# A change to a kernel

A Trainium2 kernel in raw Bass. Each change is traced through the code before it is run; then its result is given, and at the end why.

## The inputs

From the reference program:

~~~python
D_MODEL = 1024
BATCH = 1
SEQ = 1024
DEPTH = 1
CHUNK = 64
MAX_STREAM_CHUNKS = 64
POOL_WINDOWS = (2, 4, 8, 16)
POOL_GROUPS = len(POOL_WINDOWS)
D_POOL = D_MODEL // 2
POOL_GW = D_POOL // POOL_GROUPS
D_CONV = D_MODEL // 2
CONV_WIDTH = 31
N_HEADS = 8
QK_NOPE = 64
QK_ROPE = 32
V_HEAD = 64
Q_LORA = 384
KV_LORA = 256
ROPE_THETA = 10000.0
Q_BLOCK = 128
N_BRANCH = 3
OFF_CONV = D_POOL
OFF_Q = OFF_CONV + 2 * D_CONV
OFF_KV = OFF_Q + Q_LORA
OFF_KR = OFF_KV + KV_LORA
OFF_GATE = OFF_KR + QK_ROPE
D_IN = OFF_GATE + N_BRANCH * D_MODEL
IN_SPLITS = (OFF_CONV, OFF_Q, OFF_KV, OFF_KR, OFF_GATE)
N_EXPERTS = 16
N_GROUPS = 4
EXPERTS_PER_GROUP = N_EXPERTS // N_GROUPS
TOPK_GROUPS = 1
TOP_K = 2
D_EXPERT = 512
MOE_BLOCK = 128
D_PLE = 256
DEEPNORM_ALPHA = (2 * DEPTH) ** 0.25
DEEPNORM_BETA = (8 * DEPTH) ** -0.25
LN_EPS = 1e-5
RMS_EPS = 1e-6
CTX_LEN = 256
GRID_W = 64
ATTN_HEADS = 4
ATTN_HEAD_DIM = 64
ATTN_V_DIM = 2 * ATTN_HEAD_DIM
ATTN_V_W = ATTN_HEADS * ATTN_V_DIM
def setup_inputs(seed=0):
    out = dict(first_inputs(seed))
    for name, value in second_inputs(seed + 1).items():
        if name != "x":
            out[name + "_2"] = value
    return out
def setup_inputs(seed=0):
    import zlib
    import numpy as np
    out = dict(_drawn_inputs(seed))
    spreads = {}
    factors = {'conv_ln_b': 2.713,
     'q_norm_g': 3.519,
     'kv_norm_g': 3.328,
     'norm_post_ffn_2': 4.045,
     'lambda_q2_2': 5.23,
     'lambda_k2_2': 3.92,
     'subln_g_2': 2.773}
    for name, (base, spread) in spreads.items():
        noise = np.random.default_rng([zlib.crc32(name.encode()), seed]).standard_normal(out[name].shape)
        drawn = base * np.exp(spread * noise) if base else spread * noise
        out[name] = jnp.asarray(drawn.astype(out[name].dtype))
    for name, factor in factors.items():
        out[name] = (out[name] * factor).astype(out[name].dtype)
    return out
~~~

## The kernel

This version passes the check below. Parts that the changes do not touch are left out, as marked.

~~~python
from contextlib import ExitStack
import numpy as np
import concourse.bass as bass
from concourse import mybir
F32 = mybir.dt.float32
I32 = mybir.dt.int32
F32R = mybir.dt.float32r
ALU = mybir.AluOpType
ACT = mybir.ActivationFunctionType
AX = mybir.AxisListType.X
P = 128
S = 1024
D = 1024
NT = S // P
ND = D // P
HALF = 512
# ... lines 17 to 19 left out
NH1, NOPE, ROPE, VH = 8, 64, 32, 64
QD = NOPE + ROPE
TAPS = 31
PADZ = 32
PADU = 16
WINDOWS = (2, 4, 8, 16)
NE, NG, EPG = 16, 4, 4
# ... lines 27 to 34 left out
NDN = 4
GATE_W = 3 * ND * P
LAM_INIT = 0.8 - 0.6
BIG = 1e30
COLS = {}
def _columns():
    at = 0
# ... lines 42 to 55 left out
BASE = 2560
UPPER = BASE + 20672
class Chain:
    def __init__(self, eng, sem, start=0):
        self.eng, self.sem, self.start, self.n = eng, sem, start, 0
    def did(self, ins):
        ins.then_inc(self.sem, 1)
        self.n += 1
    def wait(self):
        self.eng.wait_ge(self.sem, self.start + self.n)
    def step(self, ins):
        self.did(ins)
        self.wait()
class Core:
    def __init__(self, nc, ctx, ins, out):
        self.nc, self.ins, self.out = nc, ins, out
        self.regions = {}
        self.loaded = nc.alloc_semaphore("constants_loaded")
# ... lines 74 to 76 left out
        self.ps = ctx.enter_context(nc.psum_tensor("banks", [P, 8, HALF], F32))
    def open_upper(self, ctx, name, dt=F32, first=UPPER, end=ARENA):
        self.regions[first] = end, ctx.enter_context(self.nc.sbuf_tensor(name, [P, end - first], dt))
    def place(self, at, *shape, parts=P, dt=None):
        n = int(np.prod(shape))
        first, end, tensor = 0, UPPER, self.arena
        for x in self.regions:
            if first < x <= at:
                first, (end, tensor) = x, self.regions[x]
        assert at + n <= end, (at, shape)
        v = tensor[0:parts, at - first:at - first + n]
        if dt is not None:
            v = v.bitcast(dt)
        if len(shape) == 2:
            v = v.rearrange("p (a b) -> p a b", a=shape[0])
        elif len(shape) == 3:
            v = v.rearrange("p (a b c) -> p a b c", a=shape[0], b=shape[1])
        return v
    def col(self, name, a=0, b=None):
        at, n = COLS[name]
        return self.arena[:, at + a:at + (n if b is None else b)]
    def semaphore(self, name):
        sem = self.nc.alloc_semaphore(name)
        self.used.append(sem)
        return sem
# ... lines 102 to 129 left out
    got = core.loaded
# ... lines 131 to 152 left out
    for out, turn in ((sin_arg, 0.0), (cos_arg, 0.25)):
        chain.step(v.tensor_scalar(out, ang, float(1 / two_pi), turn, ALU.mult, ALU.add))
        chain.step(v.tensor_scalar(out, out, magic, magic, ALU.add, ALU.subtract))
    for out, turn, tmp in ((sin_arg, 0.0, pos_i.bitcast(F32)), (cos_arg, 0.25, pos_i.bitcast(F32))):
# ... lines 157 to 161 left out
def norm_and_modulation(core, x_at, xhat_dram, hT, at, mod_dram, trig_dram):
    nc, ps = core.nc, core.ps
    sem = lambda n: core.semaphore("n1_" + n)
    loaded = [sem(f"loaded{i}") for i in range(NT)]
    (w_loaded, stats, rstd_done, xhat_done, turned, taken, stored, steps, pool_steps, b_loaded, act_ready,
     done, mod_taken, mod_stored, pos_loaded, trig_args, trig) = map(
# ... lines 168 to 177 left out
    row = core.place(at, HALF)
    bias = core.place(at + HALF, HALF)
# ... lines 180 to 185 left out
    with nc.Block() as block:
# ... lines 187 to 247 left out
        def _(a):
# ... lines 249 to 254 left out
            for b in range(2):
# ... lines 256 to 258 left out
                for k in range(ND):
                    n = ND * b + k
                    a.wait_ge(turned, n + 1)
                    a.activation(hT[:, k, b * HALF:(b + 1) * HALF], ps[:, n % 6, :], ACT.Identity,
                                 bias=core.col("ln_in_b", k, k + 1),
                                 scale=core.col("ln_in_g", k, k + 1)).then_inc(taken, 1)
# ... lines 265 to 271 left out
class Taps:
    def __init__(self, v, core, m, tapped, made=None):
        self.v, self.core, self.z, self.acc, self.tapped = v, core, m["z"], m["acc"], tapped
        self.made = list(made or [0] * 4)
        self.base = list(self.made)
    def one(self, ch):
        v, core, k = self.v, self.core, self.made[ch]
        acc = self.acc[:, ch, :]
        src = self.z[:, ch, k + PADZ - TAPS + 1:k + PADZ - TAPS + 1 + S]
# ... lines 281 to 290 left out
        for _ in range(n):
# ... lines 292 to 299 left out
        for _ in range(SLOT):
# ... lines 301 to 303 left out
def first_projections(core, m):
    nc, ps, hT, u, z, acc, lat = core.nc, core.ps, m["hT"], m["u"], m["z"], m["acc"], m["lat"]
    sem = lambda n: core.semaphore("in_" + n)
    loaded, high_made, low_made, taken = ([sem(f"{n}{i}") for i in range(2)] for n in (
        "w", "high", "low", "taken"))
    done, cleared, h_high, h_low = map(sem, ("done", "cleared", "h_high", "h_low"))
# ... lines 310 to 312 left out
    at = m["split"]
# ... lines 314 to 318 left out
    with nc.Block() as block:
# ... lines 320 to 353 left out
        def _(a):
            def high(k):
                a.activation(rounded(hh[:, k, :]), hT[:, k, :], ACT.Copy).then_inc(h_high, 1)
            def split(i, j):
# ... lines 358 to 360 left out
                a.activation(rounded(fl(wh[j])), fl(w[j]), ACT.Copy).then_inc(high_made[j], 1)
# ... lines 362 to 375 left out
            def keep(i, dst, first, shift, more):
                for j in range(2):
                    a.wait_ge(done, i * 2 + j + 1)
                    core.waited(a)
                    for c in range(2):
                        at = shift + c * HALF
                        t = a.activation(dst[:, bass.ds(i * 2 + (j - 2 * first), 1), at:at + HALF],
                                         ps[:, 2 * j + c:2 * j + c + 1, :], ACT.Copy)
                    t.then_inc(taken[j], 1)
                    if more:
                        split(i + 1, j)
# ... lines 387 to 392 left out
        def _(v):
            def low(k):
                v.wait_ge(h_high, k + 1)
                v.tensor_tensor(rounded(hl[:, k, :]), hT[:, k, :], plain(hh[:, k, :]),
                                ALU.subtract).then_inc(h_low, 1)
            def split(i, j):
                v.wait_ge(high_made[j], i + 1)
                v.tensor_tensor(rounded(fl(wl[j])), fl(w[j]), plain(fl(wh[j])),
                                ALU.subtract).then_inc(low_made[j], 1)
# ... lines 402 to 424 left out
                for j in range(2):
                    if i + 1 < NPAIR:
                        split(i + 1, j)
                    taps.some(SLOT)
# ... lines 429 to 436 stand in the diff
        sp.dma_start(dst, src[bass.ds(h, 1)].rearrange("a r s -> (a r) s")).then_inc(got, 16)
    sp.dma_start(k[NOPE:QD], m["kr"]).then_inc(got, 16)
KSWAP, UQ, QSWAP, UKV, UV, POOLED, UNITS = 0, 1, 7, 9, 13, 17, 21
def evicted(n):
# ... lines 441 to 445 left out
def heads_and_branches(core, m):
    nc, ps, lat, u, acc, vt = core.nc, core.ps, m["lat"], m["u"], m["acc"], m["vt"]
    sem = lambda n: core.semaphore("hb_" + n)
# ... lines 449 to 451 left out
    (uq_loaded, ukv_loaded, pw_loaded, trig_loaded, rows_stored, squared, geared, summed, rooted, inverted, scaled,
     made, turned, levels, pooled, mixed, added, centred, squared_c, var_summed, var_rooted, var_inverted, normed,
     shaped, pool_steps) = map(sem, (
         "uq_loaded", "ukv_loaded", "pw_loaded", "trig_loaded", "rows_stored", "squared", "geared", "summed",
         "rooted", "inverted", "scaled", "made", "turned", "levels", "pooled", "mixed", "added", "centred",
         "squared_c", "var_summed", "var_rooted", "var_inverted", "normed", "shaped", "pool_steps"))
    at = m["free"]
    def take(*shape, parts=P):
        nonlocal at
        n = int(np.prod(shape))
        at += n
# ... lines 463 to 474 stand in the diff
    sent = [*range(UQ, UQ + 4), *range(UKV, UKV + 4)]
    for x, n in enumerate(sent):
        dest[n] = st[x % 2]
    bank = lambda n: 4 + 2 * (n % 2)
    first_taps = taps_made()
    def wait_evicted(eng, n):
        who, count = evicted(n)
        eng.wait_ge(out[who], count)
    with nc.Block() as block:
        @block.sync
        def _(sp):
            sp.dma_start(wuq, core.ins["w_uq_k"]).then_inc(uq_loaded, 16)
            for g in range(P // 16):
                here = slice(16 * g, 16 * g + 16)
                for dst, x in ((sin_t, 1 + g % 2), (cos_t, 0)):
                    sp.dma_start(dst[here].rearrange("f (b n) -> f b n", n=P),
                                 m["trig"][x].rearrange("(b f) n -> f b n", f=16)).then_inc(trig_loaded, 16)
# ... lines 492 to 500 left out
            sp.dma_start(m["kr"], lat[0:ROPE, 5, :]).then_inc(rows_stored, 16)
            store(4)
            store(5)
            for g in range(2):
                sp.wait_ge(turned, g + 2)
                sp.dma_start(m["qr"][g], qraw[g]).then_inc(rows_stored, 16)
            store(6)
            store(7)
            sp.wait_ge(made, POOLED)
            sp.wait_ge(rows_stored, 16 * 3)
# ... lines 511 to 519 stand in the diff
                b = bank(n)
                if n >= 2:
                    wait_evicted(pe, n - 2)
                for c in range(2):
# ... lines 524 to 527 left out
            def sums(b, tiles, ready, first):
                for k, rows in enumerate(tiles):
                    pe.wait_ge(ready, first + k + 1)
                    for c in range(2):
                        t = pe.matmul(ps[:, b + c, :], core.col("ones"), col(rows, c), start=(k == 0),
                                      stop=(k == len(tiles) - 1), skip_group_check=True)
                return t
            unit(KSWAP, 1, lambda k, c: core.col("swap")[0:ROPE, 0:ROPE],
                 lambda k, c: col(lat[0:ROPE, 5, :], c), ROPE)
            sums(0, sq[0:3], squared, 0).then_inc(summed, 1)
            sums(2, sq[3:5], squared, 3).then_inc(summed, 1)
# ... lines 539 to 555 left out
            sums(2, sqc, squared_c, 0).then_inc(var_summed, 1)
# ... lines 557 to 569 left out
        def _(a):
            def evict(n):
                src = ps[:, bank(n):bank(n) + 2, :]
# ... lines 573 to 586 left out
            def root(dst, b, n, eps, done):
                a.activation(halves(dst), ps[:, b:b + 2, :], ACT.Sqrt, bias=core.col(eps),
                             scale=1.0 / n).then_inc(done, 1)
# ... lines 590 to 605 left out
            for k in range(4):
                a.wait_ge(normed, k + 1)
                a.activation(acc[:, k, :], acc[:, k, :], ACT.Silu, bias=core.col("conv_ln_b", k, k + 1),
                             scale=core.col("conv_ln_g", k, k + 1)).then_inc(shaped, 1)
# ... lines 610 to 613 left out
        def _(v):
# ... lines 615 to 626 left out
            def invert(x, ready, count, done):
                v.wait_ge(ready, count)
                v.reciprocal(rs[x], rs[x]).then_inc(done, 1)
# ... lines 630 to 658 left out
            for k in range(4):
                v.wait_ge(centred, k + 1)
                v.tensor_tensor(acc[:, k, :], acc[:, k, :], rs[0], ALU.mult).then_inc(normed, 1)
        @block.gpsimd
        def _(g):
# ... lines 664 to 683 left out
            rope(lat[0:ROPE, 5, :], ksw, ROPE)
            for x in range(2):
                wait_evicted(g, QSWAP + x)
                rope(qraw[x], qsw[x], P)
def latent_attention(core, m):
# ... lines 689 to 720 stand in the diff
                g.tensor_copy(rounded(hh[:, x, :]), hT[:, x, :]).then_inc(h_high, 1)
                g.wait_ge(h_high, x + 1)
                g.tensor_tensor(rounded(hl[:, x, :]), hT[:, x, :], plain(hh[:, x, :]),
# ... lines 724 to 835 stand in the diff
    sem = lambda n: core.semaphore("mg_" + n)
    p_loaded, stored = ([sem(f"{n}{i}") for i in range(2)] for n in ("p", "stored"))
    g_loaded = m["wg_loaded"]
    high_made, low_made, gates_made, gated, made, used, ready, steps = map(sem, (
        "high", "low", "gates_made", "gated", "made", "used", "ready", "steps"))
    GW, PW, NU, NB = GATE_W, 12 * P + 4, 6, 3
    piece = lambda t, b: t[:, b * ND * P:(b + 1) * ND * P]
    hh, hl = m["hh"], m["hl"]
    at = m["split"]
    wh, wl = core.place(at, GW), core.place(at + GW, GW)
    at = m["free"]
# ... lines 847 to 849 left out
    wg = m["wg"]
    NSG = 4
    sg = [core.place(m["hT_at"] + 2 * GW + i * HALF, HALF) for i in range(NSG)]
    last = ND // 2 - 1
    with nc.Block() as block:
        @block.sync
        def _(sp):
# ... lines 857 to 863 stand in the diff
            def store(it, j):
# ... lines 865 to 871 stand in the diff
                    load(it + 1, j)
            store(last, 0)
            store(last, 1)
# ... lines 875 to 877 left out
        def _(pe):
            with pe.Fori(0, ND // 2) as it:
                for j in range(2):
                    n0 = it * (2 * NU) + j * NU
                    for n in range(NU):
                        c, b = n // 3, n % 3
                        if c == 0:
                            pe.wait_ge(low_made, it * (2 * NB) + j * NB + b + 1)
# ... lines 886 to 903 left out
        def _(a):
            def split(it, j):
                a.wait_ge(g_loaded[j], it * 16 + 16)
                for b in range(NB):
                    a.activation(rounded(piece(wh, b)), piece(wg[j], b), ACT.Copy).then_inc(high_made, 1)
            split(0, 0)
            def turn(it, j, nxt):
                n0 = it * (2 * NU) + j * NU
                a.wait_ge(p_loaded[j], it * 16 + 16)
                for n in range(NU):
                    b = n % 3
                    a.wait_ge(gates_made, n0 + n + 1)
                    a.wait_ge(used, n0 + n + 9)
                    a.activation(sg[(n + j * NU) % NSG], ps[:, n, :], ACT.Sigmoid,
                                 bias=wp[j][:, 12 * P + b:12 * P + b + 1]).then_inc(gated, 1)
                if nxt:
                    split(*nxt)
# ... lines 921 to 926 left out
        def _(v):
            v.sem_inc(used, 2 * NU)
            def split(it, j):
                for b in range(NB):
                    v.wait_ge(high_made, it * (2 * NB) + j * NB + b + 1)
                    v.tensor_tensor(rounded(piece(wl, b)), piece(wg[j], b), plain(piece(wh, b)),
                                    ALU.subtract).then_inc(low_made, 1)
            split(0, 0)
            def turn(ch, it, j, nxt):
# ... lines 936 to 967 left out
def flat2(ps, b):
    return ps[:, b:b + 2, :].rearrange("p a b -> p (a b)")
def output_and_norm(core, m):
    nc, ps = core.nc, core.ps
    sem = lambda n: core.semaphore("og_" + n)
# ... lines 973 to 979 left out
    at = m["low"]
# ... lines 981 to 985 left out
    at = m["st_at"]
    st, mv, rstd = core.place(at, 12), core.place(at + 12, 2), core.place(at + 16, 1)
    at = m["split"]
# ... lines 989 to 995 left out
    with nc.Block() as block:
# ... lines 997 to 1042 left out
        def _(pe):
# ... lines 1044 to 1056 left out
            def turn(n):
                pe.wait_ge(h_ready, n + 1)
                if n:
                    pe.wait_ge(moved, n)
                for k in range(ND):
                    t = pe.transpose(ps[:, 2 + k // 4, (k % 4) * P:(k % 4 + 1) * P],
                                     b[f"h{n % 2}"][:, k * P:(k + 1) * P], core.col("ident"))
                t.then_inc(turned, 1)
# ... lines 1065 to 1107 left out
        def _(v):
# ... lines 1109 to 1133 left out
            def keep(n):
                v.wait_ge(routed, n + 1)
                v.tensor_copy(m["logits"][:, n * NE:(n + 1) * NE], ps[:, 4, 0:NE]).then_inc(kept, 1)
# ... lines 1137 to 1160 left out
    nc, ps = core.nc, core.ps
    sem = lambda n: core.semaphore("rt_" + n)
# ... lines 1163 to 1166 left out
    at = m["free"]
    def take(*shape):
        nonlocal at
        n = int(np.prod(shape))
        at += n
        return core.place(at - n, *shape)
    aff, sel, tmp, selm, oh1, oh2, pick, rank = (take(NT, NE) for _ in range(8))
    pair, gs = take(NT * NG), take(NT * NG)
    keep, gtmp = take(NT, NG), take(NT, NG)
    peak, wk, off = take(NT), take(NT, 2), take(NT + 1, NE)
    nb, pend, pstart = take(NE), take(NE), take(NE)
# ... lines 1178 to 1180 left out
    place, lane = take(2 * NT), take(P)
    above, in_block, in_row = take(2 * NT, NBLK + 1), take(2 * NT, NBLK), take(2 * NT, P)
    row, bias, both = take(2, HALF), take(2, HALF), take(ND, 2)
# ... lines 1184 to 1310 left out
def grouped_experts(core, m):
    nc, ps = core.nc, core.ps
    sem = lambda n: core.semaphore("e1_" + n)
    NU, NS, W = 4, 6, 2 * D
    loaded = [sem(f"slab{s}") for s in range(NS)]
    high_made = {True: sem("high_up"), False: sem("high_down")}
    low_made = {True: sem("low_up"), False: sem("low_down")}
# ... lines 1318 to 1323 left out
    at = m["low"]
    def take(*shape, dt=None):
        nonlocal at
        n = int(np.prod(shape))
        at += n
        return core.place(at - n, *shape, dt=dt)
# ... lines 1330 to 1333 left out
    at = UPPER
# ... lines 1335 to 1345 left out
            def load(j, up):
                e = sp.value_load(plan[0:1, bass.ds(j, 1)], min_val=0, max_val=NE - 1)
                need = sp.value_load(plan[0:1, bass.ds(j + NBLK, 1)], min_val=0, max_val=1)
                src = core.ins["exp_up_k"] if up else core.ins["exp_down_k"]
                for s in slabs[up]:
                    c = (s - slabs[up][0]) * W
                    sp.wait_ge(low_made[up], count(up, j, s))
                    core.waited(sp)
                    sp.dma_start(raw[s], src[bass.ds(e, 1), :, c:c + W].rearrange("a p n -> (a p) n"),
                                 cond=need, bounds_check="skip_entire_dma").then_inc(loaded[s], 16)
# ... lines 1356 to 1468 left out
            def step(j, more):
                if more:
                    for s in range(NU - 1):
                        split(j + 1, s)
                silu(j)
                if more:
                    move_x(j + 1)
                    split(j + 1, NU - 1)
                move_h(j)
                if not isinstance(j, int) or j:
                    take_y(j - 1)
                for s in range(NU, NS):
                    split(j, s)
# ... lines 1482 to 1507 left out
            def step(j, more):
                if more:
                    for s in range(NU - 1):
                        split(j + 1, s)
                gate(j)
                if more:
                    move_x(j + 1)
                    split(j + 1, NU - 1)
                move_h(j)
                for s in range(NU, NS):
                    split(j, s)
# ... lines 1519 to 1523 left out
    nc, ps, xnT = core.nc, core.ps, m["xnT"]
    sem = lambda n: core.semaphore("ce_" + n)
# ... lines 1526 to 1538 left out
    at = m["free"]
    def take(*shape, dt=None):
        nonlocal at
        n = int(np.prod(shape))
        if at < UPPER < at + n:
            at = UPPER
        at += n
        return core.place(at - n, *shape, dt=dt)
# ... lines 1547 to 1551 left out
    at = early["rest"]
# ... lines 1553 to 1557 left out
    at = UPPER + 2 * D
# ... lines 1559 to 1562 left out
    at = m["split"]
# ... lines 1564 to 1829 left out
def second_projections(core, m):
    nc, ps, xnT = core.nc, core.ps, m["xnT"]
    sem = lambda n: core.semaphore("p2_" + n)
    loaded, taken = ([sem(f"{n}{i}") for i in range(2)] for n in ("w", "taken"))
    (x_high, x_low, high_made, low_made, done, tables, swapped, sined, cosined, added, gated, steps) = map(sem, (
        "x_high", "x_low", "high", "low", "done", "tables", "swapped", "sined", "cosined", "added", "gated", "steps"))
    w = [core.place(m["free"] + i * D, ND, P) for i in range(2)]
    at = m["split"]
# ... lines 1838 to 1841 left out
    q, k, v1, u, gb = (m[n] for n in ("q", "k", "v", "u2", "gb"))
# ... lines 1843 to 1847 left out
    NU, NR, MIXED, V = len(units), 8, 12, 20
    turned = [dst for _, dst, _ in units[:NR]]
# ... lines 1850 to 1902 left out
            def take(n):
                _, dst, width = units[n]
                if dst is None:
                    return
                j = n % 2
                a.wait_ge(done, n + 1)
                if n == V:
                    a.wait_ge(added, NR)
                    a.wait_ge(gated, 4)
                a.activation(dst, ps[:, 3 * j:3 * j + 3, :].rearrange("p a b -> p (a b)")[:, 0:width], ACT.Copy)\
                 .then_inc(taken[j], 1)
# ... lines 1914 to 1967 left out
    nc, ps = core.nc, core.ps
    q, k, v1, vt = (m[n] for n in ("q", "k", "v", "v2"))
    qa, ql, ka, o = m["qa"], m["ql"], m["ka"], m["o2"]
    sem = lambda n: core.semaphore("da_" + n)
    scored, biased, exped, k_high, k_low, q_high, q_low, q_copied = ([sem(f"{n}{i}") for i in range(2)] for n in (
        "scored", "biased", "exped", "k_high", "k_low", "q_high", "q_low", "q_copied"))
    v_turned, v_moved, k_split, q_split = ([sem(f"{n}{h}") for h in range(NH2)] for n in (
        "v_turned", "v_moved", "k_split", "q_split"))
    combined, turned, moved, summed, kept, steps, gained, squared, normed, pool_steps = map(sem, (
        "combined", "turned", "moved", "summed", "kept", "steps", "gained", "squared", "normed", "pool_steps"))
    e, at_ = m["e2"], m["a2"]
    at = m["free_too"]
    def take(*shape):
        nonlocal at
        n = int(np.prod(shape))
        at += n
        return core.place(at - n, *shape)
    G = NH2 * NT
    nb, den, inv, ratio = take(4), take(4), take(4), take(4)
# ... lines 1987 to 1992 left out
    where = lambda g: (g // NT, g % NT)
# ... lines 1994 to 2049 left out
            def sums(g):
                h, _ = where(g)
                pe.wait_ge(moved, 3 * g + 3)
                for t in range(NK2):
                    own = at_[g % 2][t // 8]
                    ins = pe.matmul(ps[:, 7, 0:P], own[:, t % 8, :], vt[t // 8][:, t % 8, h * P:(h + 1) * P],
                                    start=(t == 0), stop=(t == NK2 - 1), skip_group_check=True)
                ins.then_inc(summed, 1)
# ... lines 2058 to 2090 left out
            def bias(g, i):
                x = 2 * (g % 2) + i
                v.wait_ge(scored[i], g + 1)
                v.tensor_reduce(nb[:, x:x + 1], rows[i], AX, ALU.max, negate=True).then_inc(biased[i], 1)
# ... lines 2095 to 2106 left out
            def keep(g):
                h, i = where(g)
                x = 2 * (g % 2)
                v.wait_ge(summed, g + 1)
                v.tensor_scalar(o[:, h, i * P:(i + 1) * P], ps[:, 7, 0:P], inv[:, x:x + 1], None,
                                ALU.mult).then_inc(kept, 1)
# ... lines 2113 to 2134 left out
            def exp(g, i):
                x = 2 * (g % 2) + i
                a.wait_ge(biased[i], g + 1)
                if g >= 2:
                    if i == 0:
                        a.wait_ge(combined, g - 1)
                    else:
                        a.wait_ge(turned, 3 * (g - 1))
                a.activation(e[g % 2][:, i, :], rows[i], ACT.Exp, bias=nb[:, x:x + 1],
                             accum_out=den[:, x:x + 1]).then_inc(exped[i], 1)
            def move(g, r):
                lo, hi = GROUPS[r]
                a.wait_ge(turned, 3 * g + r + 1)
                if g >= 2:
                    a.wait_ge(summed, g - 1)
                a.activation(at_[g % 2][r // 2][:, lo % 8:lo % 8 + hi - lo, :],
                             ps[:, BANK[r], 0:(hi - lo) * P].rearrange("p (a b) -> p a b", b=P), ACT.Copy)\
                 .then_inc(moved, 1)
# ... lines 2153 to 2213 left out
    nc, ps = core.nc, core.ps
    sem = lambda n: core.semaphore("mo_" + n)
# ... lines 2216 to 2219 left out
     turned, moved, routed, kept, steps, pool_steps, ff_cleared) = map(sem, (
         "zeroed", "staged", "made", "squared", "rooted", "taken", "h_ready",
         "h_squared", "h_rooted", "x_ready", "turned", "moved", "routed", "kept", "steps",
         "pool_steps", "ff_cleared"))
    o_turned, o_moved, router_loaded = map(sem, ("o_turned", "o_moved", "router"))
# ... lines 2225 to 2228 left out
    at = m["split"]
    def take(*shape):
        nonlocal at
        n = int(np.prod(shape))
        at += n
        return core.place(at - n, *shape)
# ... lines 2235 to 2239 left out
    at = UPPER
# ... lines 2241 to 2414 left out
def expert_choice(core, m):
    nc, ps = core.nc, core.ps
    sem = lambda n: core.semaphore("ec_" + n)
    centred, exped, ready, turned, steps, chosen, back, kept, flipped = map(sem, (
        "centred", "exped", "ready", "turned", "steps", "chosen", "back", "kept", "flipped"))
    at = m["free"]
    HT, NP = NT // 2, 2 * NE
    def take(n, parts=P, dt=None):
        nonlocal at
        at += n
        return core.place(at - n, n, parts=parts, dt=dt)
# ... lines 2426 to 2432 left out
    with nc.Block() as block:
# ... lines 2434 to 2438 left out
        def _(v):
# ... lines 2440 to 2451 left out
            for r in range(CAP // 8):
                best, where = val[:, 8 * r:8 * r + 8], idx[:, 8 * r:8 * r + 8]
# ... lines 2454 to 2485 left out
def chosen_experts(core, m):
    nc, ps = core.nc, core.ps
    sem = lambda n: core.semaphore("e2_" + n)
    raw, loaded = m["ring"], m["ring_loaded"]
    (high_made, low_made, used, gathered, x_turned, x_high, x_low, silu_done, h_ready,
     h_turned, h_high, h_low, y_ready, added, h_loaded) = map(sem, (
         "high", "low", "used", "gathered", "x_turned", "x_high", "x_low", "silu_done",
         "h_ready", "h_turned", "h_high", "h_low", "y_ready", "added", "h_loaded"))
    at = m["free"]
    def take(*shape, dt=None):
        nonlocal at
        n = int(np.prod(shape))
        at += n
        return core.place(at - n, *shape, dt=dt)
    x, sg, h, yo = take(D), take(FE2), take(FE2), take(D)
    at = m["split"]
# ... lines 2502 to 2511 left out
    with nc.Block() as block:
        @block.sync
        def _(sp):
            for n, (kind, e, k) in enumerate(slabs):
                if n < RAW:
                    continue
                src = core.ins["gate_up2"][e * ND + k] if kind == "up" else core.ins["down2"][e * NDN + k]
# ... lines 2519 to 2675 left out
def last_residual(core, m):
    nc = core.nc
    sem = lambda n: core.semaphore("lr_" + n)
    loaded = [sem(f"loaded{i}") for i in range(NT)]
    squared, rooted, ready, stored, pool_steps, scaled = map(sem, (
        "squared", "rooted", "ready", "stored", "pool_steps", "scaled"))
    at = m["free"]
# ... lines 2683 to 2687 left out
    with nc.Block() as block:
# ... lines 2689 to 2697 left out
        def _(a):
            for i in range(NT):
# ... lines 2700 to 2702 left out
                a.activation(sq, ff[i], ACT.Square, accum_out=ss[:, i:i + 1]).then_inc(squared, 1)
# ... lines 2704 to 2717 left out
def build(nc, ins, out):
    with ExitStack() as ctx:
        core = Core(nc, ctx, ins, out)
        small = NCOLS
        def keep(*shape, **kw):
            nonlocal small
            n = int(np.prod(shape))
            small += n
            assert small <= BASE, small
            return core.place(small - n, *shape, **kw)
        def at(x):
            return BASE + x
        def run(stage, *args):
            stage(core, *args)
        dram = core.scratch
        m = {
            "xhat": dram("xhat", [NT, P, D]), "h1": dram("h1", [NT, P, D]),
            "qn": dram("q_nope", [4, P, S]),
            "qr": dram("q_rope", [2, P, S]), "kn": dram("k_nope", [4, P, S]),
            "kr": dram("k_rope", [ROPE, S]), "trig": dram("trig", [3, P, P]), "mod": dram("modulation", [2, 6 * D]),
            "y1": dram("y1", [NBLK, P, D]),
            "h2": dram("h2", [NT, P, D]), "h3": dram("h3", [NT, P, D]), "xn": dram("xn", [NT, P, D]),
            "ff": dram("ff", [NT, P, D]), "merged": dram("merged", [ND, P, S]),
            "logits": keep(P), "weights": keep(2 * NT), "dest": keep(2 * NT, dt=I32),
            "plan": keep(3 * NBLK, dt=I32),
            "slot_token": keep(NBLK, dt=I32), "mod_cols": keep(4 * ND), "tiny": keep(4), "neg_lam": keep(1),
            "logits2": keep(P), "ec_weight": keep(NE), "ec_token": keep(NE, dt=I32),
# ... lines 2745 to 2752 left out
        m["oT"] = core.place(at(12352), 4, S)
        run(load_constants)
        with ExitStack() as own:
            core.open_upper(own, "upper_norm")
            run(norm_and_modulation, at(8192), m["xhat"], m["hT"], UPPER, m["mod"], m["trig"])
        lat_end = at(27008)
# ... lines 2759 to 2778 stand in the diff
        core.open_upper(kind, "upper_split_h", F32R, lat_end, m["free"])
        m["hh"], m["hl"] = core.place(lat_end, ND, S), core.place(lat_end + ND * S, ND, S)
        m["wg"] = [core.place(at(0) + i * GATE_W, GATE_W) for i in range(2)]
# ... lines 2782 to 2787 stand in the diff
        core.open_upper(kind, "upper_split_gates", F32R, m["split"])
        run(merge, m)
        kind.close()
        core.regions = {}
        kind = ExitStack()
        ada_end = at(29056)
        core.open_upper(kind, "upper_output", F32, UPPER, ada_end)
        m["low"], m["split"], m["wr_at"], m["st_at"] = at(0), ada_end, at(20480), at(28864)
        m["ada"] = [core.place(x, ND, HALF) for x in (at(12288), at(16384), UPPER, at(24768))]
# ... lines 2797 to 2799 left out
        core.regions = {UPPER: core.regions[UPPER]}
# ... lines 2801 to 2806 left out
        core.regions = {}
        m["y_stored"] = core.semaphore("y_stored")
        first = at(15364)
        m["early"] = {
# ... lines 2811 to 2816 left out
            "h_loaded": [core.semaphore(f"early_h{i}") for i in range(2)],
            "p_loaded": [core.semaphore(f"early_p{i}") for i in range(2)],
            "gate_loaded": [core.semaphore(f"early_gate{i}") for i in range(4)],
# ... lines 2820 to 2829 left out
        core.regions = {}
# ... lines 2831 to 2926 left out
def kernel(**inputs):
# ... lines 2928 to 2931 left out
    at = {"pool": 0, "a": 512, "gate": 1024, "cq": 1536, "ckv": 1920, "kr": 2176, "gates": 2208}
# ... lines 2933 to 2949 left out
    row = (axis // 64).astype(np.float32)[:, None] * inv
# ... lines 2951 to 2984 left out
    ins = {k: nc.dram_tensor("in_" + k, v.shape, I32 if v.dtype == np.int32 else F32,
                             kind="ExternalInput").ap() for k, v in arrays.items()}
# ... lines 2987 to 2990 left out
~~~

## The check

Each version is built for the chip and then run in the instruction-level simulator with its race detector on. The run must end, and the outputs must be finite and agree with the reference within bounds. A version can fail by a data race, a semaphore race, a deadlock, NaN or inf, wrong values, a read of memory that it has not written, or a refusal by the build. The simulator fills memory that was never written with NaN and refuses most reads of bytes that still belong to an earlier tile.

## Change 1, to the kernel above

~~~diff
--- before.py
+++ after.py
@@ -429,8 +429,8 @@
             assert taps.made == taps_made(), (taps.made, taps_made())
             for ch in range(4):
                 v.wait_ge(tapped[ch], taps.made[ch])
-def load_heads(sp, m, h, j):
-    q, k, got = m["q1"][j], m["k1"][j], m["q_loaded"][j]
+def load_heads(sp, m, h, x, j):
+    q, k, got = m["q1"][x][j], m["k1"][x][j], m["q_loaded"][x][j]
     for dst, src in ((q[0:NOPE], m["qn"].rearrange("t (h r) s -> (t h) r s", h=2)),
                      (q[NOPE:QD], m["qr"].rearrange("t (h r) s -> (t h) r s", h=4)),
                      (k[0:NOPE], m["kn"].rearrange("t (h r) s -> (t h) r s", h=2))):
@@ -463,12 +463,11 @@
         return core.place(at - n, *shape, parts=parts)
     t1, t2 = take(PADU + S), take(PADU + S)
     wp, ksw = take(4, P), take(S, parts=ROPE)
-    qsw = [take(S) for _ in range(2)]
     wuq, wukv = take(3, 6 * P), take(2, 2 * HALF)
     sin_t, cos_t = take(S), take(S)
     st, qraw, more, rs = ([take(S) for _ in range(2)] for _ in range(4))
     sq = [st[0], st[1], qraw[0], more[0], more[1]]
-    sqc = [*more, take(S), take(S)]
+    qsw, sqc = more, [core.place(m["z_at"] + k * S, S) for k in range(4)]
     halves = lambda t: t.rearrange("p (a b) -> p a b", a=2)
     col = lambda t, c: t[:, c * HALF:(c + 1) * HALF]
     dest = {KSWAP: ksw, UQ + 4: qraw[0], UQ + 5: qraw[1], QSWAP: qsw[0], QSWAP + 1: qsw[1]}
@@ -511,9 +510,9 @@
             for q in stored:
                 sp.wait_ge(q, 16 * 4)
             for j in range(2):
-                load_heads(sp, m, j, j)
+                load_heads(sp, m, j, 0, j)
             for j in range(2):
-                sp.wait_ge(m["q_loaded"][j], 16 * 4)
+                sp.wait_ge(m["q_loaded"][0][j], 16 * 4)
         @block.tensor
         def _(pe):
             def unit(n, kk, lhs, rhs, rows=P):
@@ -689,32 +688,29 @@
     nc, ps, vt, oT = core.nc, core.ps, m["vt"], m["oT"]
     sem = lambda n: core.semaphore("at_" + n)
     q_loaded = m["q_loaded"]
-    scored, biased, exped, turned, moved, summed, normed, steps, o_turned, o_moved, h_high, h_low = map(sem, (
-        "scored", "biased", "exped", "turned", "moved", "summed", "normed", "steps", "o_turned",
-        "o_moved", "h_high", "h_low"))
-    q, k = m["q1"], m["k1"]
+    scored, biased, exped, normed, turned, moved, summed, kept, steps, h_high, h_low = map(sem, (
+        "scored", "biased", "exped", "normed", "turned", "moved", "summed", "kept", "steps", "h_high", "h_low"))
     at = UPPER + 4 * S
     e = [core.place(at + i * S, S) for i in range(2)]
     tiny = core.place(at + 2 * S, 16)
-    at = m["free"]
-    pt = [core.place(at + i * S, NT, P) for i in range(2)]
-    o = core.place(at + 2 * S, NT, NH1 * VH)
+    pt = [core.place(m["free"] + i * S, NT, P) for i in range(2)]
     hT, hh, hl = m["hT"], m["hh"], m["hl"]
     mx, nb, den, rec = (tiny[:, 4 * i:4 * i + 4] for i in range(4))
     scale = float(QD) ** -0.5
     N = 2 * NT
+    G = N * NH1 // 2
+    where = lambda g: (g // N, g % N // 2, g % 2)
     with nc.Block() as block:
         @block.sync
         def _(sp):
-            with sp.Fori(1, NH1 // 2) as it:
+            sp.wait_ge(h_low, ND)
+            for it in range(1, NH1 // 2):
+                if it >= 2:
+                    sp.wait_ge(scored, N * (it - 1))
                 for j in range(2):
-                    sp.wait_ge(scored, it * N + (NT * j + NT))
-                    load_heads(sp, m, it * 2 + j, j)
-            sp.wait_ge(h_low, ND)
-            for j in range(2):
-                sp.dma_start(m["wg"][j], core.ins["merge_w"][j][:, 0:GATE_W]).then_inc(m["wg_loaded"][j], 16)
-            for j in range(2):
-                sp.wait_ge(m["wg_loaded"][j], 16)
+                    load_heads(sp, m, 2 * it + j, it % 2, j)
+            sp.dma_start(m["wg"][0], core.ins["merge_w"][0][:, 0:GATE_W]).then_inc(m["wg_loaded"][0], 16)
+            sp.wait_ge(m["wg_loaded"][0], 16)
         @block.gpsimd
         def _(g):
             for x in range(ND):
@@ -724,112 +720,99 @@
                                 ALU.subtract).then_inc(h_low, 1)
         @block.tensor
         def _(pe):
-            pe.sem_inc(scored, N)
-            pe.sem_inc(turned, 2)
-            pe.sem_inc(summed, 2)
-            with pe.Fori(0, NH1 // 2) as it:
-                def scores(n):
-                    i, j = n % NT, n // NT
-                    if i == 0:
-                        pe.wait_ge(q_loaded[j], it * 64 + 64)
-                    pe.wait_ge(exped, it * N + n + 1)
-                    keys = (i + 1) * P
-                    for c in range(0, keys, HALF):
-                        wd = min(HALF, keys - c)
-                        t = pe.matmul(ps[:, 2 * (n % 2) + c // HALF, 0:wd], q[j][:, i * P:(i + 1) * P],
-                                      k[j][:, c:c + wd], start=True, stop=True)
-                    t.then_inc(scored, 1)
-                def turn(n):
-                    i = n % NT
-                    pe.wait_ge(exped, it * N + n + 3)
-                    pe.wait_ge(moved, it * N + n)
-                    for t in range(i + 1):
-                        ins = pe.transpose(ps[:, 4 + t // 4, (t % 4) * P:(t % 4 + 1) * P],
-                                           e[n % 2][:, t * P:(t + 1) * P], core.col("ident"))
-                    ins.then_inc(turned, 1)
-                def sums(n):
-                    i, j = n % NT, n // NT
-                    pe.wait_ge(moved, it * N + n + 1)
-                    pe.wait_ge(normed, it * N + n + 3)
-                    for t in range(i + 1):
-                        ins = pe.matmul(ps[:, 6 + n % 2, 0:VH], pt[n % 2][:, t, :],
-                                        vt[:, t, bass.ds(it * (2 * VH) + j * VH, VH)],
-                                        start=(t == 0), stop=(t == i))
-                    ins.then_inc(summed, 1)
-                scores(0)
-                scores(1)
-                for n in range(N):
-                    turn(n)
-                    if n + 2 < N:
-                        scores(n + 2)
-                    if n:
-                        sums(n - 1)
-                sums(N - 1)
-            for i in range(NT):
-                pe.wait_ge(normed, NH1 * NT + 4)
-                if i >= 2:
-                    pe.wait_ge(o_moved, i - 1)
-                for t in range(4):
-                    ins = pe.transpose(ps[:, i % 2, t * P:(t + 1) * P], o[:, i, t * P:(t + 1) * P],
-                                       core.col("ident"))
-                ins.then_inc(o_turned, 1)
+            def scores(g):
+                it, i, j = where(g)
+                x = it % 2
+                if i == 0:
+                    pe.wait_ge(q_loaded[x][j], 64 * (it // 2 + 1))
+                if g >= 2:
+                    pe.wait_ge(exped, g - 1)
+                keys = (i + 1) * P
+                for c in range(0, keys, HALF):
+                    wd = min(HALF, keys - c)
+                    t = pe.matmul(ps[:, 2 * j + c // HALF, 0:wd], m["q1"][x][j][:, i * P:(i + 1) * P],
+                                  m["k1"][x][j][:, c:c + wd], start=True, stop=True)
+                t.then_inc(scored, 1)
+            def turn(g):
+                _, i, j = where(g)
+                pe.wait_ge(normed, g + 1)
+                if g:
+                    pe.wait_ge(moved, g)
+                for t in range(i + 1):
+                    ins = pe.transpose(ps[:, 4 + t // 4, (t % 4) * P:(t % 4 + 1) * P],
+                                       e[j][:, t * P:(t + 1) * P], core.col("ident"))
+                ins.then_inc(turned, 1)
+            def sums(x):
+                it, i, _ = where(2 * x)
+                pe.wait_ge(moved, 2 * x + 2)
+                if x >= 2:
+                    pe.wait_ge(kept, x - 1)
+                for t in range(i + 1):
+                    for j in range(2):
+                        h = 2 * it + j
+                        ins = pe.matmul(ps[64 * j:64 * j + 64, 6 + x % 2, 0:P], vt[:, t, h * VH:(h + 1) * VH],
+                                        pt[j][:, t, :], start=(t == 0), stop=(t == i), skip_group_check=True)
+                ins.then_inc(summed, 1)
+            scores(0)
+            scores(1)
+            for g in range(G):
+                turn(g)
+                if g + 2 < G:
+                    scores(g + 2)
+                if g % 2:
+                    sums(g // 2)
         @block.vector
         def _(v):
-            v.sem_inc(normed, 4)
-            per = 3 * N
-            with v.Fori(0, NH1 // 2) as it:
-                c = Chain(v, steps, it * per)
-                def bias(n):
-                    i = n % NT
-                    v.wait_ge(scored, it * N + n + 1 + N)
-                    row = ps[:, 2 * (n % 2):2 * (n % 2) + 2, :].rearrange("p a b -> p (a b)")
-                    c.step(v.memset(row[0:64, i * P + 64:(i + 1) * P], -BIG))
-                    c.step(v.reduce_max(mx[:, n % 2:n % 2 + 1], row[:, 0:(i + 1) * P], AX))
-                    v.tensor_scalar(nb[:, n % 2:n % 2 + 1], mx[:, n % 2:n % 2 + 1], -scale, None,
-                                    ALU.mult).then_inc(biased, 1)
-                def normalise(n):
-                    i, j, x = n % NT, n // NT, n % 4
-                    v.wait_ge(summed, it * N + n + 3)
-                    c.step(v.reciprocal(rec[:, x:x + 1], den[:, x:x + 1]))
-                    v.tensor_scalar(o[:, i, bass.ds(it * (2 * VH) + j * VH, VH)],
-                                    ps[:, 6 + n % 2, 0:VH], rec[:, x:x + 1], None,
-                                    ALU.mult).then_inc(normed, 1)
-                bias(0)
-                bias(1)
-                for n in range(N):
-                    if n + 2 < N:
-                        bias(n + 2)
-                    if n:
-                        normalise(n - 1)
-                normalise(N - 1)
-                assert c.n == per
-            for i in range(NT):
-                v.wait_ge(o_turned, i + 1)
-                v.tensor_copy(oT[:, :, i * P:(i + 1) * P],
-                              ps[:, i % 2, :].rearrange("p (a b) -> p a b", a=4)).then_inc(o_moved, 1)
+            c = Chain(v, steps)
+            def bias(g):
+                _, i, j = where(g)
+                v.wait_ge(scored, g + 1)
+                row = flat2(ps, 2 * j)
+                c.step(v.memset(row[0:64, i * P + 64:(i + 1) * P], -BIG))
+                c.step(v.reduce_max(mx[:, j:j + 1], row[:, 0:(i + 1) * P], AX))
+                v.tensor_scalar(nb[:, j:j + 1], mx[:, j:j + 1], -scale, None, ALU.mult).then_inc(biased, 1)
+            def normalise(g):
+                _, i, j = where(g)
+                v.wait_ge(exped, g + 1)
+                c.step(v.reciprocal(rec[:, j:j + 1], den[:, j:j + 1]))
+                row = e[j][:, 0:(i + 1) * P]
+                v.tensor_scalar(row, row, rec[:, j:j + 1], None, ALU.mult).then_inc(normed, 1)
+            def keep(x):
+                it, i, _ = where(2 * x)
+                v.wait_ge(summed, x + 1)
+                v.tensor_copy(oT[:, it, i * P:(i + 1) * P], ps[:, 6 + x % 2, 0:P]).then_inc(kept, 1)
+            bias(0)
+            bias(1)
+            normalise(0)
+            for g in range(G):
+                if g + 1 < G:
+                    normalise(g + 1)
+                if g + 2 < G:
+                    bias(g + 2)
+                if g % 2 == 0 and g:
+                    keep(g // 2 - 1)
+            keep(G // 2 - 1)
         @block.scalar
         def _(a):
-            a.sem_inc(exped, 2)
-            with a.Fori(0, NH1 // 2) as it:
-                def exp(n):
-                    i = n % NT
-                    a.wait_ge(biased, it * N + n + 1)
-                    a.wait_ge(turned, it * N + n + 1)
-                    a.wait_ge(normed, it * N + n + 1)
-                    row = ps[:, 2 * (n % 2):2 * (n % 2) + 2, :].rearrange("p a b -> p (a b)")
-                    a.activation(e[n % 2][:, 0:(i + 1) * P], row[:, 0:(i + 1) * P], ACT.Exp,
-                                 bias=nb[:, n % 2:n % 2 + 1], scale=scale,
-                                 accum_out=den[:, n % 4:n % 4 + 1]).then_inc(exped, 1)
-                exp(0)
-                for n in range(N):
-                    i = n % NT
-                    if n + 1 < N:
-                        exp(n + 1)
-                    a.wait_ge(turned, it * N + n + 3)
-                    a.wait_ge(summed, it * N + n + 1)
-                    src = ps[:, 4:6, :].rearrange("p a b -> p (a b)")
-                    a.activation(pt[n % 2].rearrange("p a b -> p (a b)")[:, 0:(i + 1) * P],
-                                 src[:, 0:(i + 1) * P], ACT.Copy).then_inc(moved, 1)
+            def exp(g):
+                _, i, j = where(g)
+                a.wait_ge(biased, g + 1)
+                if g >= 2:
+                    a.wait_ge(turned, g - 1)
+                a.activation(e[j][:, 0:(i + 1) * P], flat2(ps, 2 * j)[:, 0:(i + 1) * P], ACT.Exp,
+                             bias=nb[:, j:j + 1], scale=scale, accum_out=den[:, j:j + 1]).then_inc(exped, 1)
+            def move(g):
+                _, i, j = where(g)
+                a.wait_ge(turned, g + 1)
+                if g >= 2:
+                    a.wait_ge(summed, g // 2)
+                a.activation(pt[j].rearrange("p a b -> p (a b)")[:, 0:(i + 1) * P], flat2(ps, 4)[:, 0:(i + 1) * P],
+                             ACT.Copy).then_inc(moved, 1)
+            exp(0)
+            for g in range(G):
+                if g + 1 < G:
+                    exp(g + 1)
+                move(g)
 def merge(core, m):
     nc, ps = core.nc, core.ps
     branch = (m["poolT"], m["acc"], m["oT"])
@@ -857,7 +840,8 @@
             def load(it, j, gates=True):
                 t = it * 2 + j
                 if gates:
-                    sp.wait_ge(low_made, t * NB - NB)
+                    if not isinstance(it, int):
+                        sp.wait_ge(low_made, t * NB - NB)
                     sp.dma_start(wg[j], core.ins["merge_w"][t][:, 0:GW]).then_inc(g_loaded[j], 16)
                 sp.wait_ge(used, it * (2 * NU) + j * NU + 1)
                 sp.dma_start(wp[j], core.ins["merge_w"][t][:, GW:GW + PW]).then_inc(p_loaded[j], 16)
@@ -865,7 +849,7 @@
                 sp.wait_ge(ready, it * 4 + 2 * j + 2)
                 sp.dma_start(m["merged"][it * 2 + j], out[j]).then_inc(stored[j], 16)
             load(0, 0, False)
-            load(0, 1, False)
+            load(0, 1)
             with sp.Fori(0, last) as it:
                 for j in range(2):
                     store(it, j)
@@ -2759,20 +2743,21 @@
         kind = ExitStack()
         core.open_upper(kind, "upper_latent", F32, UPPER, lat_end)
         m["lat"] = core.place(UPPER, 6, S)
-        m["w_at"], m["acc_at"] = lat_end, at(16576)
+        m["w_at"], m["acc_at"], m["z_at"] = lat_end, at(16576), at(12352)
         with ExitStack() as own:
             m["split"] = at(29056)
             core.open_upper(own, "upper_tiles", F32, lat_end, m["split"])
             core.open_upper(own, "upper_split_in", F32R, m["split"])
             run(first_projections, m)
         core.regions = {UPPER: core.regions[UPPER]}
-        m["vt"] = core.place(at(12352), NT, HALF)
-        m["q1"] = [core.place(UPPER + i * 2 * S, S, parts=QD) for i in range(2)]
-        m["k1"] = [core.place(UPPER + i * 2 * S + S, S, parts=QD) for i in range(2)]
-        m["q_loaded"] = [core.semaphore(f"heads_q{i}") for i in range(2)]
+        sets = [UPPER, at(4096)]
+        m["q1"] = [[core.place(x + i * 2 * S, S, parts=QD) for i in range(2)] for x in sets]
+        m["k1"] = [[core.place(x + i * 2 * S + S, S, parts=QD) for i in range(2)] for x in sets]
+        m["q_loaded"] = [[core.semaphore(f"heads_q{x}{i}") for i in range(2)] for x in range(2)]
         with ExitStack() as own:
             core.open_upper(own, "upper_heads", F32, lat_end)
             m["free"] = lat_end
+            m["vt"] = core.place(at(45440), NT, HALF)
             run(heads_and_branches, m)
         core.regions = {UPPER: core.regions[UPPER]}
         m["free"] = at(43392)
@@ -2782,6 +2767,7 @@
         m["wg_loaded"] = [core.semaphore(f"gates_w{i}") for i in range(2)]
         with ExitStack() as own:
             core.open_upper(own, "upper_attention", F32, m["free"])
+            m["vt"] = core.place(at(45440), NT, HALF)
             run(latent_attention, m)
         del core.regions[m["free"]]
         m["hT_at"], m["free"], m["split"] = at(0), UPPER, m["free"]
~~~

### Trace

1. Hunks in order.
- `load_heads`: takes a set `x`; `q1`, `k1`, `q_loaded` become two sets of two.
- `heads_and_branches` layout: `qsw` aliases `more`; `sqc` moves to `m["z_at"]`.
- Its sync tail loads heads 0, 1 into set 0.
- `latent_attention` setup: `o`, `o_turned`, `o_moved` go; `kept`, `G`, `where` come.
- Sync: unrolled loads; only `wg[0]` is prefetched.
- Tensor, vector, scalar: unrolled over g; `e` is normalised in place; `sums` writes banks 6/7 with heads on partition halves; `keep` writes `oT`.
- `merge`: `load(0, 1)` now loads `wg[1]`.
- `build`: `z_at = at(12352)`, set 1 at `at(4096)`, `vt` at `at(45440)`.

2. Addresses, in elements from BASE. UPPER is 20672, `lat_end` 27008. In heads, the printed takes from 27008 are 2080 + 1536 + 2304 + 2048 + 2048 + 8192 = 18208, ending at 45216, below `vt` at 45440..49536. The old layout had four more S and ended at 49312. ARENA is left out, so whether 49536 fits is not shown; the growth is 224 elements, 896 bytes, and absolute 52096 × 4 = 208384 bytes. In attention `pt` spans 43392..45440, so `vt` follows it exactly; old `o` occupied 45440..49536 in that same region, which shows that the space exists.

3. Who writes `vt` under the name that is read? `heads_and_branches` writes it through the tensor "upper_heads", opened at `lat_end`. That tensor is freed when `own` closes. Then `open_upper(kind, "upper_split_h", F32R, lat_end, m["free"])` covers 27008..43392 and `open_upper(own, "upper_attention", F32, m["free"])` covers 43392 onward. The new line `m["vt"] = core.place(at(45440), NT, HALF)` resolves in `place` to the region with the largest `first <= at`, which is "upper_attention". Nothing in `latent_attention` writes that view: the only writes into "upper_attention" are `move` into `pt`. `sums(0)` reads `vt[:, 0, 0:64]` as the stationary operand. The address may well coincide with the old bytes, but they were written under "upper_heads". In the passing version `vt` lay in the arena, one tensor throughout, and the printed build keeps `core.regions[UPPER]` alive precisely where data crosses stages (`lat`, `q1`). So `sums(0)` reads either never-written memory or bytes that belong to an earlier tile, and the check refuses both, on every schedule.

4. Is `qsw = more` safe? `more` is `sq[3:5]`, read by `sums(2, sq[3:5], squared, 3)`, an early matmul group. The eviction of unit QSWAP (7, 8) follows matmuls later in PE order, and the Trainium skill, "PSUM — Partial Sum Buffer", states that matmuls start and complete in program order. The old code reused `more` for `sqc`; that use is gone. The evict body is left out; the printed lines show no clash.

5. `sqc` at 12352..16448 takes the bytes of `z`, below `acc` at 16576. The heads block still holds `first_taps = taps_made()`, so remaining taps read `z` there. `sqc` squares the centred `acc`, which follows the taps by data dependence; whether channel k's square waits for all taps on the overlapping channel (rows of `z` are padded by PADZ) is decided in lines left out. Removing `vt` from these bytes removes an earlier writer. This stays open as a lesser risk.

6. Set 1 at 4096..8192. `wg[0]` is 0..3072, `wg[1]` 3072..6144, so `wg[1]` overlaps set 1 and is rightly deferred. The loads follow `sp.wait_ge(h_low, ND)`, after GpSimd's last read of `hT`, the same guard the `wg` load uses. In `merge`, `load(0, 1)` skips the `low_made` wait, whose value would be 1·3 − 3 = 0; ScalarE's split of j = 1 waits `g_loaded[1] >= 16`, met by this DMA. Later loads receive `it + 1`, a loop value, and keep the wait.

7. Head loads. N = 16, G = 64, `where(37)` = (2, 2, 1). it = 1 fills fresh set 1. it = 2 waits `scored >= 16`, all scores of it = 0, then refills set 0. it = 3 waits `scored >= 32` and refills set 1. Each load gives 4 × 16 = 64; PE waits 64 for it = 0, 1 and 128 for it = 2, 3. The second load on a semaphore is issued only after scores that waited for the first. The sets are consistent.

8. Score banks 2j, 2j+1. `scores(g)` waits `exped >= g − 1`, so `exp(g − 2)`, the last reader of that pair, is done; `bias(g − 2)` came before it through `biased`. `exp(g)` overwrites `e[j]` after `turned >= g − 1`, which implies `normalise(g − 2)` finished reading `den[j]`. `bias(g + 2)` rewrites `nb[j]` after `scored >= g + 3`, which follows `exp(g)`. `rec[j]` is rewritten by `normalise(g)` after `exped >= g + 1`, which follows `normed` of g − 2. In-place scaling is an exact overlap, not a partial one.

9. Banks 4, 5: `turn(g)` waits `moved >= g`; `move(g)` waits `turned >= g + 1`. `move(2)` overwrites `pt[0]` after `summed >= 1`, that is `sums(0)`; `move(63)` waits 31, `sums(30)`. These close.

10. `sums(x)`: lhsT is [128 keys, 64], rhs [128 keys, 128 queries], output 64 partitions × 128, starting at 0 or 64. Two groups share a bank, on quadrants 0–1 and 2–3; the same skill page says groups in different quadrants of one bank are independent and different column tiles may share a bank. `sums(2)` waits `kept >= 1` before reusing bank 6. `oT[:, it, ...]` holds features 128·it onward, heads 2it and 2it+1, as the old transposes gave. `oT` overlaps `sqc`, dead since the previous block.

11. Deadlock? PE order: s0 s1 t0 s2 t1 s3 sums0 t2. VectorE: b0 b1 n0 n1 b2 n2 b3 n3 b4 keep0. ScalarE: e0 e1 m0 e2 m1 e3 m2. e2 needs b2, which needs s2 after t0; s3 needs e1; sums0 needs m1, after e2 and t1; n3 needs e3, which needs b3 and t1; b4 needs s4, after t2 (n2, m1); m2 needs t2 and sums0. `keep(0)` precedes `sums(2)`, issued at g = 5. At the end `keep(30)` runs at g = 62, `keep(31)` last. Every wait is met.

12. Weighing. The rewritten attention loop closes on races, counts and shapes. The `sqc` aliasing of step 5 would be met earlier but is only possible and rests on unprinted lines. The read of `vt` through "upper_attention", a tensor under which nothing wrote it, is certain on the printed lines. The run is expected to stop at the first matmul of `sums(0)` on that read.

Verdict before the run: it reads memory that it has not written, or goes out of bounds (chance of passing: 30 in 100).

### Result

The version read memory that it had not written, or went out of bounds.

~~~text
RuntimeError: Attempt to read data for sbuf tensor upper_attention (id: 13) accessed memory that's potentially conflicting with
  - upper_heads (line 79, 
~~~

## Trying a fix

Step 3 found this fault. The message's "upper_attention" (id 13) is the tensor through which `sums` reads `vt`; "upper_heads" is the closed tensor that wrote it. Line 79 is in the cut entry for "upper_heads". A DRAM round trip supplies the missing write and keeps the layout.

~~~diff
--- before.py
+++ after.py
@@ -512,4 +512,8 @@
             for j in range(2):
                 load_heads(sp, m, j, 0, j)
+            for n in range(UV, POOLED):
+                wait_evicted(sp, n)
+            sp.dma_start(m["v_rows"], vt).then_inc(rows_stored, 16)
+            sp.wait_ge(rows_stored, 16 * 4)
             for j in range(2):
                 sp.wait_ge(m["q_loaded"][0][j], 16 * 4)
@@ -700,8 +704,10 @@
     N = 2 * NT
     G = N * NH1 // 2
+    v_loaded = sem("v_loaded")
     where = lambda g: (g // N, g % N // 2, g % 2)
     with nc.Block() as block:
         @block.sync
         def _(sp):
+            sp.dma_start(vt, m["v_rows"]).then_inc(v_loaded, 16)
             sp.wait_ge(h_low, ND)
             for it in range(1, NH1 // 2):
@@ -745,4 +751,6 @@
             def sums(x):
                 it, i, _ = where(2 * x)
+                if x == 0:
+                    pe.wait_ge(v_loaded, 16)
                 pe.wait_ge(moved, 2 * x + 2)
                 if x >= 2:
@@ -2723,4 +2731,5 @@
             "h2": dram("h2", [NT, P, D]), "h3": dram("h3", [NT, P, D]), "xn": dram("xn", [NT, P, D]),
             "ff": dram("ff", [NT, P, D]), "merged": dram("merged", [ND, P, S]),
+            "v_rows": dram("v_rows", [P, NT, HALF]),
             "logits": keep(P), "weights": keep(2 * NT), "dest": keep(2 * NT, dt=I32),
             "plan": keep(3 * NBLK, dt=I32),
~~~

The store follows the evictions of units 13 to 16 and ends at `rows_stored` 64, after three earlier increments. The next block loads `vt` under "upper_attention", and PE waits for 16 before `sums(0)`. SBUF space is unchanged, with one more semaphore. The left-out `evicted` and a later fault in the rewritten loop, never run past this read, are the remaining risks; the traced counts close. Chance of passing: 77 in 100.

The patched version passed the check.

The run confirms the DRAM round trip: the reload writes `vt` through the tensor that `sums` reads, so the fault is cured. It was not run on a chip. That units 13 to 16 are the evictions that fill `vt`, and which counts `wait_evicted` waits for, rests on lines left out, the body of `evicted` among them. No other printed place needs mending.

## Why change 1 failed

The deciding rule is the checker's, stated under "The check": most reads of bytes that still belong to an earlier tile are refused, and the message shows the read of `vt` through "upper_attention" to be one of them. Before the change `vt` lay at `at(12352)`, below UPPER, in the arena, one tensor that stayed open across both stages.

On a chip the values of the failing version survive only if both tensors map offset 45440 to one address; the code printed does not settle that (not run).

The trace in hindsight. Step 3 decided it, by resolving both `place` calls by hand. The message settles its either-or: the bytes still belonged to the earlier tensor. Step 2's remark that nothing shows whether 49536 fits is false, as its own last sentence shows: the old `o` ended at 49536, in a region that also ran to `ARENA`, and `place` asserts that end. Steps 4 and 5 rested in part on left-out lines; the patched version keeps `qsw = more` and `sqc` on `z_at` unchanged and the check accepted them, which settles nothing about the chip.

To carry over. When a change re-places a buffer at the same offset in a later stage, resolve each `place` to its tensor and check that the bytes are written under the tensor through which they are read. For data that crosses a closed allocation, a tensor that stays open or a store and reload with waits serves.
